# A change to a kernel

A Trainium2 kernel in raw Bass. Each change is traced through the code before it is run; then its result is given, and at the end why.

## The inputs

From the reference program:

~~~python
D_MODEL = 1024
BATCH = 1
SEQ = 1024
DEPTH = 1
CHUNK = 64
GDN_HEADS = 4
GDN_DK = 128
GDN_DV = 128
GDN_CONV = 4
SWA_Q_HEADS = 8
SWA_KV_HEADS = 2
SWA_HEAD_DIM = 64
WINDOW = 128
WIN_CHUNKS = WINDOW // CHUNK
D_MIX = GDN_HEADS * GDN_DV + SWA_Q_HEADS * SWA_HEAD_DIM
GDN_QKV = 2 * GDN_HEADS * GDN_DK + GDN_HEADS * GDN_DV
GDN_Z = GDN_HEADS * GDN_DV
SWA_Q = SWA_Q_HEADS * SWA_HEAD_DIM
SWA_KV = SWA_KV_HEADS * SWA_HEAD_DIM
D_PROJ = GDN_QKV + GDN_Z + 2 * GDN_HEADS + SWA_Q + 2 * SWA_KV
N_GROUPS = 4
EXPERTS_PER_GROUP = 4
N_EXPERTS = N_GROUPS * EXPERTS_PER_GROUP
TOP_K = 2
D_EXPERT = 256
EPS = 1e-6
kernel_name = "hybrid_gdn_swa_sink_hier_moe"
_drawn_inputs = setup_inputs
def setup_inputs(seed: int = 0) -> dict:
    key = jax.random.key(seed)
    ks = jax.random.split(key, 20)
    f32 = jnp.float32
    nrm = lambda k, shape, s: jax.random.normal(k, shape, f32) * s
    dt = jnp.exp(jax.random.uniform(ks[4], (DEPTH, GDN_HEADS), f32, np.log(1e-3), np.log(1e-1)))
    return {
        "x": jax.random.normal(ks[0], (BATCH, SEQ, D_MODEL), f32),
        "attn_norm_g": 1.0 + nrm(ks[1], (DEPTH, D_MODEL), 0.02),
        "w_in": nrm(ks[2], (DEPTH, D_MODEL, D_PROJ), D_MODEL ** -0.5),
        "conv_w": nrm(ks[3], (DEPTH, GDN_CONV, GDN_QKV), GDN_CONV ** -0.5),
        "gdn_a_log": jnp.log(jax.random.uniform(ks[5], (DEPTH, GDN_HEADS), f32, 1.0, 16.0)),
        "gdn_dt_bias": dt + jnp.log(-jnp.expm1(-dt)),
        "gdn_out_norm_g": 1.0 + nrm(ks[6], (DEPTH, GDN_DV), 0.02),
        "swa_q_norm_g": 1.0 + nrm(ks[7], (DEPTH, SWA_HEAD_DIM), 0.02),
        "swa_k_norm_g": 1.0 + nrm(ks[8], (DEPTH, SWA_HEAD_DIM), 0.02),
        "swa_sinks": nrm(ks[9], (DEPTH, SWA_Q_HEADS), 0.5),
        "w_out": nrm(ks[10], (DEPTH, D_MIX, D_MODEL), D_MIX ** -0.5),
        "ffn_norm_g": 1.0 + nrm(ks[11], (DEPTH, D_MODEL), 0.02),
        "w_group": nrm(ks[12], (DEPTH, D_MODEL, N_GROUPS), D_MODEL ** -0.5),
        "b_group": nrm(ks[13], (DEPTH, N_GROUPS), 0.01),
        "w_expert": nrm(ks[14], (DEPTH, D_MODEL, N_EXPERTS), D_MODEL ** -0.5),
        "b_expert": nrm(ks[15], (DEPTH, N_EXPERTS), 0.01),
        "w_gate_up": nrm(ks[16], (DEPTH, N_EXPERTS, D_MODEL, 2 * D_EXPERT), D_MODEL ** -0.5),
        "w_down": nrm(ks[17], (DEPTH, N_EXPERTS, D_EXPERT, D_MODEL), D_EXPERT ** -0.5),
    }
def setup_inputs(seed=0):
    import zlib
    import numpy as np
    out = dict(_drawn_inputs(seed))
    spreads = {}
    factors = {'attn_norm_g': 2.721,
     'gdn_out_norm_g': 13.13,
     'swa_q_norm_g': 8.0,
     'swa_k_norm_g': 8.0,
     'swa_sinks': 8.0,
     'b_group': 64.0,
     'b_expert': 64.0,
     'ffn_norm_g': 8.0}
    for name, (base, spread) in spreads.items():
        noise = np.random.default_rng([zlib.crc32(name.encode()), seed]).standard_normal(out[name].shape)
        drawn = base * np.exp(spread * noise) if base else spread * noise
        out[name] = __import__('jax').numpy.asarray(drawn.astype(out[name].dtype))
    for name, factor in factors.items():
        out[name] = (out[name] * factor).astype(out[name].dtype)
    return out
~~~

## The kernel

This version passes the check below. Parts that the changes do not touch are left out, as marked.

~~~python
from collections import namedtuple
from contextlib import ExitStack
import numpy as np
import concourse.bass as bass
from concourse import mybir
F32 = mybir.dt.float32
I32 = mybir.dt.int32
ALU = mybir.AluOpType
ACT = mybir.ActivationFunctionType
# ... lines 10 to 16 stand in the diff
KD = D // P
H = 4
HP = H * P
DPROJ = 2824
QH, KVH, DH = 8, 2, 64
GRP = QH // KVH
CH = 64
QK = (QH + KVH) * DH
Z0, AL0, BE0, SQ0 = 0, HP, HP + H, HP + 2 * H
SK0 = SQ0 + QH * DH
SV0 = SK0 + KVH * DH
TAIL = SV0 + KVH * DH
CHUNKS = [(0, 512), (512, 512), (1024, 512), (1536, 512), (2048, 512), (2560, 264)]
# ... lines 30 to 33 left out
GROUPS, EPG, NE, DE = 4, 4, 16, 256
NL = GROUPS + NE
TOPK = 2
SLOT_TILES = (TOPK * T - NE) // P + NE
LEVELS = [2, 4, 8, 16, 32, 64]
RSQRT_MAGIC = 0x5F3759DF
NSMALL = 15
VF, VS, VB, VL = 17, 12, 38, 12
BIG = 1e30
def build(nc, x, attn_norm_g, w_in, conv_w, a_log, dt_bias, out_norm_g, q_norm_g, k_norm_g, sinks,
          w_out, ffn_norm_g, w_group, b_group, w_expert, b_expert, w_gate_up, w_down, out, dbg=None):
    with ExitStack() as ctx:
        def sb(name, shape, dt=F32):
# ... lines 47 to 55 stand in the diff
        ones = sb("ones", [P])
        upper = sb("upper", [P])
        upper_strict = sb("upper_strict", [P])
        level_mask = sb("level_mask", [1 + len(LEVELS), P])
        gain1 = sb("gain1", [KD])
        gain2 = sb("gain2", [KD])
        cw = sb("cw", [KW, 3 * H])
        rows = sb("rows", [2 * DH + P + 3 * H + QH + NL])
        GQ, GO, DT, AL, SI, BL = np.cumsum([0, 2 * DH, P, H, H, QH]).tolist()
        gqk = rows[:, GQ:GQ + 2 * DH]
        g_out = rows[:, GO:GO + P]
        dtb = rows[:, DT:DT + H]
        neg_a = rows[:, AL:AL + H]
# ... lines 69 to 72 left out
        xt = sb("xt", [D])
# ... lines 74 to 94 left out
        S = sb("S", [H, P])
# ... lines 96 to 102 left out
        def part(*shape):
            n = int(np.prod(shape))
            a = free[:, taken[0]:taken[0] + n]
            taken[0] += n
            assert taken[0] <= KD * DPROJ
            if len(shape) == 2:
                return a.rearrange("p (a b) -> p a b", a=shape[0])
            if len(shape) == 3:
                return a.rearrange("p (a b c) -> p a b c", a=shape[0], b=shape[1])
            return a
        wgu = [part(KD, 2 * DE) for _ in range(2)]
        wdn = [part(DE // P, D) for _ in range(2)]
        hg = [part(D) for _ in range(2)]
        hgT = [part(KD, P) for _ in range(2)]
        yo = [part(D) for _ in range(2)]
        tnh, glu, gluT = part(DE), part(DE), part(DE // P, P)
        gmax, m1, m2, sump, gate1, gate2, seen = [part(NT) for _ in range(7)]
        og, es, e1, e2 = [part(NT, GROUPS) for _ in range(4)]
        ex = part(NT * GROUPS + NT)
        prod, pick1, pick2, both_picks = [part(NT, GROUPS, EPG) for _ in range(4)]
        run, slot = part(NT + 1, NE), part(NT, NE)
        over = part(NE, NT)
        tiles_of, tiles_to, base = part(NE), part(NE), part(NE)
        slots = part(TOPK * NT)
        slots_i, mod_i, div_i = [part(TOPK * NT).bitcast(I32) for _ in range(3)]
        mod_f, div_f = part(TOPK * NT), part(TOPK * NT)
        iota_i = part(P).bitcast(I32)
        iota_f, tok_f = part(P), part(NT)
        step_f = part(NT)
# ... lines 132 to 143 stand in the diff
        xr = sc[:, :, :].rearrange("p h n -> p (h n)")
        yT, hT2, r, o, o2, kd = pT, pT, vt, X, Y, kn
        pm = [ctx.enter_context(nc.psum_tensor(f"pm{i}", [P, 512], F32)) for i in range(8)]
        def heads(bank, n=P):
            return bank[:, 0:4 * n].rearrange("p (h n) -> p h n", h=4)
        def wide(ap4, n=P):
            return ap4.unsqueeze(2).broadcast_to([P, ap4.shape[1], n])
        L = sems("gain1_loaded consts_loaded ident_made masks_made weights_ready dve_consts x_loaded xr_loaded mid_stored masked")
        w_loaded = [ctx.enter_context(nc.semaphore(f"w_loaded{c}")) for c in range(NC_)]
        wo_loaded = ctx.enter_context(nc.semaphore("wo_loaded"))
        F = sems("ssx_ready h_scaled h_turned hT_ready chunk_done chunk_copied turned ci_copied halo_ready conv_step"
                 " conv_done tanh_ready qkvT_ready sq_ready swa_squared swa_gained qkn_ready u_ready"
                 " exp_ready ln_ready la_ready tz_ready hz_ready gsz_ready front_step scale_step")
        B = sems("kv_turned small_done gi_done kn_ready vt_ready kn_turned knT_ready diff_ready dT_exp dT_ready"
                 " eg_ready kk_done qk_done aT_ready qkT_ready aTm_ready xT0_ready x0_turned x0_copied y_done"
                 " y_copied z_done zt_done x_updated xT_updated ks_done r_ready v0_done v_ready o2_done kd_ready s_done s_updated"
# ... lines 160 to 175 stand in the diff
            with eng.Fori(1, SLOT_TILES // 2 - 1) as u:
                step(2 * u + 1, 1, u)
                step(2 * u + 2, 0, u + 1)
# ... lines 179 to 184 stand in the diff
        def run_tiles(start, front, body, late, eng):
            start(0)
            front(0)
            body(0, 1, None, 2)
            with eng.Fori(1, NT - 2) as i:
                body(i, i + 1, i - 1, i + 2)
            body(NT - 2, NT - 1, NT - 3, None)
            body(NT - 1, None, NT - 2, None)
            late(NT - 1)
        @block.sync
        def _(sp):
            def col(ap1, n):
                return ap1.rearrange("(k p) -> p k", p=P)
# ... lines 198 to 213 left out
            sp.dma_start(xt[:, :], x[0, 0:P, :]).then_inc(L.x_loaded, 16)
            def load_w(c):
                c0, n = CHUNKS[c]
                sp.dma_start(w_sb[:, :, c0:c0 + n],
                             w_in[0, :, c0:c0 + n].rearrange("(k p) n -> p k n", p=P)).then_inc(w_loaded[c], 16)
            sp.dma_start(gain1[:, :], attn_norm_g[0].rearrange("(k p) -> p k", p=P),
                         allow_slow_non_contiguous=True).then_inc(L.gain1_loaded, 16)
            load_w(0)
            for dst, src in small:
                sp.dma_start(dst, src, allow_slow_non_contiguous=True).then_inc(L.consts_loaded, 16)
            def load_rest(t):
                load_w(1)
                load_w(2)
                load_x(1)
                for c in range(3, NC_):
                    load_w(c)
                sp.dma_start(wo_sb[:, :, :], w_out[0].rearrange("(k p) n -> p k n", p=P)).then_inc(wo_loaded, 16)
            def load_x(t):
                if later(t):
                    sp.wait_ge(F.h_turned, t)
# ... lines 234 to 240 stand in the diff
                if nn is not None:
                    load_x(nn)
                if pv is not None:
                    store(pv)
# ... lines 245 to 252 stand in the diff
                    return
                with sp.If(n_used > m):
                    whole()
                with sp.Else():
                    sign()
            def load_w1(m, b):
                e = sp.value_load(texp[0:1, bass.ds(m, 1)], min_val=0, max_val=NE - 1)
                def load(dst, src):
                    if not isinstance(m, int) or m > 1:
                        sp.wait_ge(M.gu_done, m - 1)
                    sp.dma_start(dst, src).then_inc(w1_loaded[b], 16)
                if_used(m, lambda: load(wgu[b], w_gate_up[0, bass.ds(e, 1)].rearrange("o (k p) n -> p (o k) n", p=P)),
                        lambda: load(wgu[b][0:1, 0, :], w_gate_up[0, 0, 0:1, :]))
            def load_w2(m, b):
                e = sp.value_load(texp[0:1, bass.ds(m, 1)], min_val=0, max_val=NE - 1)
                def load(dst, src):
                    if not isinstance(m, int) or m > 1:
                        sp.wait_ge(M.down_done, 2 * m - 2)
# ... lines 271 to 280 stand in the diff
            load_w2(0, 0)
            load_w1(1, 1)
            load_w2(1, 1)
            load_w1(2, 0)
# ... lines 285 to 303 stand in the diff
                return pe.matmul(o_, lhsT=l_, rhs=r_, start=start, stop=stop, skip_group_check=True)
            def turn(o_, in_):
                return pe.transpose(o_, in_, ident[:, :])
            def turn_h(t):
                pe.wait_ge(F.h_scaled, t + 1)
                if not isinstance(t, int) or t:
                    pe.wait_ge(F.chunk_copied, 6 * t)
                for k in range(KD):
                    ins = turn(pm[k // 4][:, (k % 4) * P:(k % 4 + 1) * P], xt[:, k * P:(k + 1) * P])
                ins.then_inc(F.h_turned, 1)
            def project(t, c):
                c0, n = CHUNKS[c]
                if c < 2:
# ... lines 317 to 325 left out
                for k in range(KD):
                    ins = mm(pm[BANK[c]][:, 0:n], hT[:, k, :], w_sb[:, k, c0:c0 + n], k == 0, k == KD - 1)
# ... lines 328 to 354 left out
            def out_half(t, n):
                pe.wait_ge(B.yT_ready, t + 1)
                for k in range(KD):
                    ins = mm(pm[6 + n][:, :], yT[:, k, :], wo_sb[:, k, n * 512:(n + 1) * 512], k == 0, k == KD - 1)
# ... lines 359 to 364 left out
            def logits(t):
                pe.wait_ge(B.hT2_ready, 2 * t + 2)
                for k in range(KD):
                    ins = mm(pm[6][:, 0:NL], hT2[:, k, :], w_rt[:, k, :], k == 0, k == KD - 1)
# ... lines 369 to 375 left out
            def body(t, nx, pv, nn):
                if not later(t):
                    pe.wait_ge(wo_loaded, 16)
                    pe.wait_ge(L.masks_made, 1)
                    pe.wait_ge(L.consts_loaded, 16 * NSMALL)
# ... lines 381 to 399 left out
                for h in range(H):
                    ins = mm(pm[5][:, h * P:(h + 1) * P], la[:, h:h + 1].broadcast_to([P, P]), upper[:, :])
                ins.then_inc(B.gi_done, 1)
                mm(pm[4][:, 8:8 + H], upper[:, :], la)
                mm(pm[4][:, 12:12 + H], ones[:, :], la)
                pe.wait_ge(F.sq_ready, t + 1)
                for h in range(2 * H):
                    ins = mm(pm[4][:, h:h + 1], ctmp[:, h, :], ones[:, 0:1])
# ... lines 408 to 418 left out
                for h in range(H):
                    ins = mm(pm[3][:, h * P:(h + 1) * P], knT[:, h, :], knT[:, h, :])
                ins.then_inc(B.kk_done, 1)
                pe.wait_ge(B.diff_ready, t + 1)
                for h in range(H):
                    ins = mm(pm[5][:, h * P:(h + 1) * P], knT[:, h, :], qkvT[:, h, :])
# ... lines 425 to 434 left out
                for l in range(n):
# ... lines 436 to 440 left out
                    for h in range(H):
                        ins = mm(pm[3][:, h * P:(h + 1) * P], aTm[:, l % 2, h, :], X[:, h, :])
                    ins.then_inc(B.y_done, 1)
                    if l == 0:
                        if later(t):
                            pe.wait_ge(B.s_updated, t)
                        for h in range(H):
                            ins = mm(pm[4][:, h * P:(h + 1) * P], knT[:, h, :], S[:, h, :])
# ... lines 449 to 475 left out
                    if l < n - 1:
                        for h in range(H):
                            ins = mm(pm[2][:, h * P:(h + 1) * P], XT[:, h, :], Y[:, h, :])
                    else:
                        for h in range(H):
                            ins = mm(pm[2][:, h * P:(h + 1) * P], qkvT[:, h, :], S[:, h, :])
# ... lines 482 to 484 left out
                    for h in range(H):
                        ins = mm(pm[5][:, h * P:(h + 1) * P], Y[:, h, :], XT[:, h, :])
                    ins.then_inc(B.zt_done, 1)
                    if l == 2:
                        pe.wait_ge(B.qT_ready, t + 1)
                        pe.wait_ge(B.kWin_ready, t + 1)
                        mm(pm[6][:, 0:P], ident[:, :], ident[:, :])
                        for kv in range(KVH):
                            for half in range(2):
# ... lines 494 to 496 left out
                                for g in range(GRP):
                                    ins = mm(pm[6 + kv][half * CH:(half + 1) * CH, g * P:(g + 1) * P],
# ... lines 499 to 502 left out
                for half in range(2):
                    for h in range(QH):
                        kv, g = h // GRP, h % GRP
                        ins = mm(pm[6 + kv][half * CH:(half + 1) * CH, g * (DH + 1):(g + 1) * (DH + 1)],
# ... lines 507 to 510 left out
                for h in range(H):
                    ins = mm(pm[3][:, h * P:(h + 1) * P], XT[:, h, :], r[:, h, :])
# ... lines 513 to 517 left out
                for h in range(H):
                    ins = mm(pm[5][:, h * P:(h + 1) * P], kd[:, h, :], V[:, h, :])
                ins.then_inc(B.s_done, 1)
                for h in range(H):
                    ins = mm(pm[4][:, h * P:(h + 1) * P], qkT[:, h, :], V[:, h, :])
                ins.then_inc(B.o2_done, 1)
                if nn is not None:
                    project(nn, 0)
            pe.wait_ge(L.ident_made, 1)
            run_tiles(start, front, body, late, pe)
            pe.wait_ge(R.picks, 1)
            picks = both_picks.rearrange("p t g e -> p (t g e)")
            mm(pm[0][:, 0:P], upper_strict[:, :], picks)
# ... lines 531 to 537 stand in the diff
            def if_used(m, products, nothing):
                if isinstance(m, int) and m < NE:
                    products()
                    return
                with pe.If(n_used > m):
                    products()
                with pe.Else():
                    nothing()
            def turn_rows(m, b, u):
                pe.wait_ge(gathered[b], 16 * u + 16)
                if later(m):
                    pe.wait_ge(M.hT_ready, 2 * m)
                for k in range(KD):
                    ins = turn(pm[k // 4][:, (k % 4) * P:(k % 4 + 1) * P], hg[b][:, k * P:(k + 1) * P])
                ins.then_inc(M.turned, 1)
            def gate_up(m, b, u):
                pe.wait_ge(M.hT_ready, 2 * m + 2)
                pe.wait_ge(w1_loaded[b], 16 * u + 16)
                def products():
                    for k in range(KD):
                        ins = mm(pm[2 + b][:, :], hgT[b][:, k, :], wgu[b][:, k, :], k == 0, k == KD - 1)
                    ins.then_inc(M.gu_done, 1)
                def nothing():
                    mm(pm[2 + b][:, 0:4], ident[:, :], ident[:, 0:4]).then_inc(M.gu_done, 1)
                if_used(m, products, nothing)
            def down(m, b, u):
                pe.wait_ge(M.glu_ready, m + 1)
                for k in range(DE // P):
                    ins = turn(pm[4][:, k * P:(k + 1) * P], glu[:, k * P:(k + 1) * P])
                ins.then_inc(M.glu_turned, 1)
                pe.wait_ge(w2_loaded[b], 16 * u + 16)
                if later(m):
                    pe.wait_ge(M.y0_ready, m)
                    pe.wait_ge(M.y1_ready, m)
                pe.wait_ge(M.gluT_ready, m + 1)
                def products():
                    for n in range(2):
                        for k in range(DE // P):
                            ins = mm(pm[6 + n][:, :], gluT[:, k, :], wdn[b][:, k, n * 512:(n + 1) * 512], k == 0,
                                     k == DE // P - 1)
                        ins.then_inc(M.down_done, 1)
                def nothing():
                    for n in range(2):
                        mm(pm[6 + n][:, 0:4], ident[:, :], ident[:, 0:4]).then_inc(M.down_done, 1)
                if_used(m, products, nothing)
            def step(m, b, u):
                if not isinstance(m, int) or m < SLOT_TILES - 1:
                    turn_rows(m + 1, 1 - b, u + b)
                gate_up(m, b, u)
                if later(m):
                    down(m - 1, 1 - b, u - 1 + b)
            turn_rows(0, 0, 0)
            run_slots(pe, step, lambda: down(SLOT_TILES - 1, 0, SLOT_TILES // 2))
        @block.scalar
        def _(act):
            def square_x(t):
                act.wait_ge(L.x_loaded, 16 * t + 16)
                act.activation(pT[:, :, :], xt[:, :].rearrange("p (k n) -> p k n", n=P), ACT.Square,
                               accum_out=fs[:, 0:1]).then_inc(F.ssx_ready, 1)
            def copy_chunk(t, c):
# ... lines 598 to 605 left out
                act.activation(dst, pm[BANK[c]][:, 0:n], ACT.Copy).then_inc(F.chunk_copied, 1)
            def copy_ci(t, j):
# ... lines 608 to 610 left out
                act.activation(ci[:, H * j:H * j + H, HALO:HALO + P], heads(pm[TURN_BANK[j]]), ACT.Copy).then_inc(F.ci_copied, 1)
            def gates(t):
# ... lines 613 to 616 left out
                act.activation(fs[:, 24:24 + H], tail[:, BE0:BE0 + H], ACT.Tanh, scale=0.5)
                if later(t):
                    act.wait_ge(B.ya_ready, t)
                act.activation(gsz[:, :, :], tail[:, Z0:Z0 + HP].rearrange("p (h n) -> p h n", h=H), ACT.Tanh,
                               scale=0.5).then_inc(F.tz_ready, 1)
# ... lines 622 to 633 left out
            def front(t):
                act.wait_ge(L.consts_loaded, 16 * NSMALL)
                act.activation(neg_a, neg_a, ACT.Exp).then_inc(L.weights_ready, 1)
                for c in range(3):
                    copy_chunk(t, c)
                act.wait_ge(L.masks_made, 1)
# ... lines 640 to 648 left out
            def copy_yT(t):
                act.wait_ge(B.y_turned, t + 1)
                act.activation(yT[:, 0:4, :], heads(pm[6]), ACT.Copy)
                act.activation(yT[:, 4:8, :], heads(pm[7]), ACT.Copy).then_inc(B.yT_ready, 1)
            def square_xm(t):
                act.wait_ge(B.xm_ready, 2 * t + 2)
                act.activation(y_mix[:, :], xr, ACT.Square, accum_out=bs[:, 88:89]).then_inc(B.ss2_ready, 1)
# ... lines 656 to 658 left out
            def body(t, nx, pv, nn):
# ... lines 660 to 667 left out
                act.activation(vt[:, :, :], heads(pm[3]), ACT.Copy).then_inc(B.vt_ready, 1)
# ... lines 669 to 672 left out
                act.activation(knT[:, :, :], heads(pm[2]), ACT.Copy).then_inc(B.knT_ready, 1)
# ... lines 674 to 677 left out
                act.activation(X[:, :, :], heads(pm[2]), ACT.Copy).then_inc(B.x0_copied, 1)
                for l in range(len(LEVELS)):
                    act.wait_ge(B.y_done, 6 * t + l + 1)
                    act.activation(Y[:, :, :], heads(pm[3]), ACT.Copy).then_inc(B.y_copied, 1)
# ... lines 682 to 684 left out
                    if l == 2:
                        act.wait_ge(B.swa_turned, t + 1)
                        act.activation(qT[:, :, :], heads(pm[6]), ACT.Copy).then_inc(B.qT_ready, 1)
                        act.wait_ge(B.kOld_ready, t + 1)
                        act.activation(kWin[:, 0:3:2, :], pm[7][:, 0:P].rearrange("p (a b) -> p a b", a=2),
                                       ACT.Copy).then_inc(B.kWin_ready, 1)
# ... lines 691 to 696 left out
                    if l == 4:
                        act.wait_ge(B.sc_ready, t + 1)
                        act.activation(sc[:, :, :], sc[:, :, :], ACT.Exp, scale=DH ** -0.5).then_inc(B.p_ready, 1)
                        act.activation(bs[:, 56:64], bs[:, 48:56], ACT.Exp, scale=DH ** -0.5).then_inc(B.sink_exp, 1)
                        ahead(4)
                act.wait_ge(B.p_turned, t + 1)
                act.activation(pT[:, 0:4, :], heads(pm[6]), ACT.Copy)
                act.activation(pT[:, 4:8, :], heads(pm[7]), ACT.Copy).then_inc(B.pT_ready, 1)
                ahead(5)
                if nx is not None:
                    swa_squares(nx)
                    silu(nx)
                    gates(nx)
                    squares(nx)
# ... lines 711 to 716 stand in the diff
                    act.wait_ge(M.glu_ready, m)
                act.activation(tnh, pm[2 + b][:, 0:DE], ACT.Tanh, scale=0.5).then_inc(M.tanh_ready, 1)
                if later(m):
                    copy_out(m - 1, 1 - b, u - 1 + b)
            def copy_out(m, b, u):
# ... lines 722 to 728 stand in the diff
            def stepper(sem, t, per):
                count = [0]
                def step(ins):
                    count[0] += 1
                    ins.then_inc(sem, 1)
                    v.wait_ge(sem, per * t + count[0])
                return step, count
            def rsqrt(step, y, a, tmp, src, scale):
                step(v.tensor_scalar(a, src, scale, EPS, ALU.mult, ALU.add))
                step(v.tensor_scalar(y.bitcast(I32), a.bitcast(I32), 1, None, ALU.logical_shift_right))
                step(v.tensor_scalar(y.bitcast(I32), y.bitcast(I32), -1, RSQRT_MAGIC, ALU.mult, ALU.add))
                for _i in range(3):
                    step(v.tensor_tensor(tmp, y, y, ALU.mult))
                    step(v.scalar_tensor_tensor(tmp, tmp, -0.5, a, ALU.mult, ALU.mult))
                    step(v.scalar_tensor_tensor(y, tmp, 1.5, y, ALU.add, ALU.mult))
            class Front:
# ... lines 745 to 748 left out
                def scale_x(self):
                    v.wait_ge(F.ssx_ready, self.t + 1)
                    rsqrt(self.scale_step, fs[:, 1:2], fs[:, 2:3], fs[:, 3:4], fs[:, 0:1], 1.0 / D)
                    v.tensor_scalar(xt[:, :], xt[:, :], fs[:, 1:2], None, ALU.mult).then_inc(F.h_scaled, 1)
                    assert self.scale_count[0] == VS, self.scale_count
                def copy_hT(self):
                    v.wait_ge(F.h_turned, self.t + 1)
                    if not later(self.t):
                        v.wait_ge(L.gain1_loaded, 16)
# ... lines 758 to 760 left out
                def gate_inputs(self):
                    v.wait_ge(F.chunk_copied, 6 * self.t + 5)
                    self.step(v.tensor_tensor(fs[:, 4:8], tail[:, AL0:AL0 + H], dtb, ALU.add))
                    self.step(v.tensor_scalar(fs[:, 12:16], fs[:, 4:8], 0.0, None, ALU.max))
                    v.scalar_tensor_tensor(fs[:, 8:12], fs[:, 12:16], -2.0, fs[:, 4:8], ALU.mult,
                                           ALU.add).then_inc(F.u_ready, 1)
                def gate_outputs(self):
                    v.wait_ge(F.ln_ready, self.t + 1)
                    self.step(v.tensor_scalar(fs[:, 4:8], fs[:, 4:8], 0.0, None, ALU.max))
                    self.step(v.tensor_tensor(fs[:, 16:20], fs[:, 16:20], fs[:, 4:8], ALU.add))
                    v.wait_ge(F.tz_ready, self.t + 1)
                    v.tensor_tensor(fs[:, 20:24], fs[:, 16:20], neg_a, ALU.mult)
                    v.tensor_scalar(fs[:, 28:32], fs[:, 24:28], 0.5, 0.5, ALU.mult, ALU.add).then_inc(F.la_ready, 1)
                    v.wait_ge(F.hz_ready, self.t + 1)
                    v.scalar_tensor_tensor(gsz[:, :, :], gsz[:, :, :], 1.0,
                                           tail[:, Z0:Z0 + HP].rearrange("p (h n) -> p h n", h=H),
                                           ALU.add, ALU.mult).then_inc(F.gsz_ready, 1)
                def attention_norm(self):
                    v.wait_ge(F.swa_squared, self.t + 1)
                    self.step(v.tensor_reduce(fs[:, 32:42], qkg[:, :, :], AX_X, ALU.add))
# ... lines 781 to 788 left out
                def silu(self):
                    v.wait_ge(F.tanh_ready, self.t + 1)
                    v.scalar_tensor_tensor(qkvT[:, :, :], ctmp[:, :, :], 1.0, cv[:, :, :], ALU.add,
# ... lines 792 to 796 left out
            def front(t):
                v.wait_ge(L.consts_loaded, 16 * NSMALL)
                v.wait_ge(L.weights_ready, 1)
# ... lines 800 to 802 left out
                v.tensor_scalar(cw[:, :, :], cw[:, :, :], 0.5, None, ALU.mult).then_inc(L.dve_consts, 1)
                v.wait_ge(L.dve_consts, 1)
                v.wait_ge(L.masks_made, 1)
# ... lines 806 to 814 left out
            class Late:
# ... lines 816 to 818 left out
                def add_x(self, n):
                    if n == 0:
                        v.wait_ge(L.xr_loaded, 16 * self.t + 16)
                    v.wait_ge(B.out_done, 2 * self.t + n + 1)
                    v.tensor_tensor(xr[:, 512 * n:512 * n + 512], xr[:, 512 * n:512 * n + 512], pm[6 + n][:, :],
                                    ALU.add).then_inc(B.xm_ready, 1)
                def norm(self):
                    v.wait_ge(B.ss2_ready, self.t + 1)
                    rsqrt(self.step, bs[:, 89:90], bs[:, 90:91], bs[:, 91:92], bs[:, 88:89], 1.0 / D)
                    v.tensor_scalar(y_mix[:, :], xr, bs[:, 89:90], None, ALU.mult).then_inc(B.hm_ready, 1)
# ... lines 829 to 834 left out
                def copy_logits(self):
                    v.wait_ge(B.logits_done, self.t + 1)
                    v.tensor_tensor(lg[:, bass.ds(self.t, 1), :], pm[6][:, 0:NL].unsqueeze(1), b_rt.unsqueeze(1),
                                    ALU.add).then_inc(B.lg_ready, 1)
# ... lines 839 to 845 left out
            def body(t, nx_, pv_, nn_):
# ... lines 847 to 888 left out
                for l in range(len(LEVELS)):
# ... lines 890 to 908 left out
                    if l == 2:
                        v.wait_ge(B.scores_done, t + 1)
                        if later(t):
                            v.wait_ge(L.mid_stored, 32 * t)
                        top = bs[:, 64:72]
                        for kv in range(KVH):
                            src = heads(pm[6 + kv])
                            if not later(t):
                                v.tensor_tensor(sc[:, 4 * kv:4 * kv + 4, :], src,
                                                key_mask[:, None, :].broadcast_to([P, GRP, P]),
                                                ALU.add).then_inc(L.masked, 1)
                                v.wait_ge(L.masked, kv + 1)
# ... lines 921 to 938 left out
                for kv in range(KVH):
                    ins = v.tensor_tensor(bs[:, 96 + 4 * kv:100 + 4 * kv], pv_out[kv][:, :, DH],
                                          bs[:, 56 + 4 * kv:60 + 4 * kv], ALU.add)
# ... lines 942 to 949 left out
                v.tensor_tensor(S[:, :, :], S[:, :, :], heads(pm[5]), ALU.add).then_inc(B.s_updated, 1)
                v.wait_ge(B.o2_done, t + 1)
                step(v.tensor_tensor(o[:, :, :], o[:, :, :], heads(pm[4]), ALU.add))
# ... lines 953 to 956 left out
                step(v.tensor_reduce(bs[:, 72:76], o2[:, :, :], AX_X, ALU.add))
# ... lines 958 to 970 left out
            v.wait_ge(R.iotas, 1)
            step, count = stepper(R.route_step, 0, 0)
# ... lines 973 to 984 left out
            tt(og, gl, over_last(gmax, GROUPS), ALU.is_equal)
            first_only(og)
            tt(prod, el, over_last(og, EPG), ALU.mult)
            step(v.tensor_reduce(es, prod.rearrange("p t g e -> p t e g"), AX_X, ALU.add))
            step(v.tensor_reduce(m1, es, AX_X, ALU.max))
            tt(e1, es, over_last(m1, EPG), ALU.is_equal)
            first_only(e1)
            step(v.scalar_tensor_tensor(es, e1, -BIG, es, ALU.mult, ALU.add))
            step(v.tensor_reduce(m2, es, AX_X, ALU.max))
            tt(e2, es, over_last(m2, EPG), ALU.is_equal)
            first_only(e2)
            v.tensor_tensor(ex[:, NT * GROUPS:], m2, m1, ALU.subtract).then_inc(R.exp_in, 1)
            for pick, e in ((pick1, e1), (pick2, e2)):
                tt(pick, over_last(og, EPG), e.unsqueeze(2).broadcast_to([P, NT, GROUPS, EPG]), ALU.mult)
            v.tensor_tensor(both_picks, pick1, pick2, ALU.add).then_inc(R.picks, 1)
            v.wait_ge(R.exp_out, 1)
            step(v.tensor_reduce(sump, ex[:, 0:NT * GROUPS].rearrange("p (t g) -> p t g", g=GROUPS), AX_X, ALU.add))
            step(v.scalar_tensor_tensor(sump, ex[:, NT * GROUPS:], 1.0, sump, ALU.add, ALU.mult))
            step(v.reciprocal(gate1, sump))
            tt(gate2, gate1, ex[:, NT * GROUPS:], ALU.mult)
            v.wait_ge(R.counts, 1)
            step(v.memset(run[:, 0, :], 0.0))
            tot = pm[0][:, P:2 * P].rearrange("p (t e) -> p t e", e=NE)
            for t in range(NT):
                tt(run[:, t + 1, :], tot[:, t, :], run[:, t, :], ALU.add)
            tt(slot, pm[0][:, 0:P].rearrange("p (t e) -> p t e", e=NE), run[:, 0:NT, :], ALU.add)
            tt(over, over_last(run[:, NT, :], NT), step_f.unsqueeze(1).broadcast_to([P, NE, NT]), ALU.is_gt)
            step(v.tensor_reduce(tiles_of, over, AX_X, ALU.add))
            step(v.tensor_tensor_scan(tiles_to, ones[:, 0:NE], tiles_of, 0.0, ALU.mult, ALU.add))
            tt(base, tiles_to, tiles_of, ALU.subtract)
            step(v.scalar_tensor_tensor(slot, base.unsqueeze(1).broadcast_to([P, NT, NE]), float(P), slot,
                                        ALU.mult, ALU.add))
            for c, pick in enumerate((pick1, pick2)):
                tt(prod, pick, slot.rearrange("p t (g e) -> p t g e", g=GROUPS), ALU.mult)
                step(v.tensor_reduce(slots[:, c * NT:(c + 1) * NT], prod.rearrange("p t g e -> p t (g e)"), AX_X, ALU.add))
            tt(past[0:1], tiles_to[0:1].unsqueeze(1).broadcast_to([1, SLOT_TILES + 1, NE]),
               over_last(iota_f[0:1, 0:SLOT_TILES + 1], NE), ALU.is_le)
            step(v.tensor_reduce(texp_f[0:1], past[0:1], AX_X, ALU.add))
            step(v.tensor_scalar(texp_f[0:1], texp_f[0:1], float(NE - 1), None, ALU.min))
            step(v.tensor_copy(texp[0:1], texp_f[0:1]))
            step(v.tensor_copy(used[0:1], tiles_to[0:1, NE - 1:NE]))
            step(v.tensor_copy(slots_i, slots))
            step(v.tensor_scalar(mod_i, slots_i, P - 1, None, ALU.bitwise_and))
            step(v.tensor_scalar(div_i, slots_i, P.bit_length() - 1, None, ALU.logical_shift_right))
            step(v.tensor_copy(mod_f, mod_i))
# ... lines 1030 to 1039 stand in the diff
                    if n == 0 and (not isinstance(m, int) or m > 1):
                        v.wait_ge(M.gu_done, m - 1)
                    v.tensor_tensor(hgT[b][:, 4 * n:4 * n + 4, :], heads(pm[n]), wide(gain2[:, 4 * n:4 * n + 4]),
                                    ALU.mult).then_inc(M.hT_ready, 1)
            def swiglu(m, b, u):
                v.wait_ge(M.tanh_ready, m + 1)
                if later(m):
                    v.wait_ge(M.glu_turned, m)
                v.scalar_tensor_tensor(tnh, tnh, 1.0, pm[2 + b][:, 0:DE], ALU.add, ALU.mult).then_inc(M.glu_step, 1)
                v.wait_ge(M.glu_step, m + 1)
                v.scalar_tensor_tensor(glu, tnh, 0.5, pm[2 + b][:, DE:2 * DE], ALU.mult, ALU.mult).then_inc(M.glu_ready, 1)
            def copy_out(m, b, u):
                v.wait_ge(M.glu_turned, m + 1)
                v.tensor_copy(gluT, pm[4][:, 0:DE].rearrange("p (k n) -> p k n", n=P)).then_inc(M.gluT_ready, 1)
# ... lines 1054 to 1060 stand in the diff
                if later(m):
                    copy_out(m - 1, 1 - b, u - 1 + b)
# ... lines 1063 to 1078 stand in the diff
            count = [0]
            def step(ins):
                count[0] += 1
                ins.then_inc(made, 1)
                g.wait_ge(made, count[0])
            def select(m, pattern, base, cm, op=ALU.is_ge, fill=0.0):
                step(g.affine_select(out=m, in_=m, pattern=pattern, compare_op=op, fill=fill, base=base,
                                     channel_multiplier=cm))
            step(g.memset(ones[:, :], 1.0))
            step(g.memset(ident[:, :], 0.0))
            g.affine_select(out=ident[:, :], in_=ident[:, :], pattern=[[-1, P]], compare_op=ALU.not_equal, fill=1.0,
                            base=0, channel_multiplier=1).then_inc(L.ident_made, 1)
            step(g.memset(upper[:, :], 1.0))
# ... lines 1092 to 1107 left out
            g.memset(ci[:, :, :], 0.0).then_inc(L.masks_made, 1)
            g.wait_ge(L.masks_made, 1)
            g.wait_ge(L.dve_consts, 1)
# ... lines 1111 to 1118 left out
            def conv(t):
# ... lines 1120 to 1123 left out
                for j in range(1, KW):
                    g.tensor_tensor(ctmp[:, :, :], ci[:, :, j:j + P], wide(cw[:, j, :]), ALU.mult).then_inc(F.conv_step, 1)
                    g.wait_ge(F.conv_step, (2 * KW - 3) * t + 2 * j - 1)
                    ins = g.tensor_tensor(cv, cv, ctmp[:, :, :], ALU.add)
# ... lines 1128 to 1156 left out
                copy(vWin[0:CH, 0, :, 0:DH], vin[0:CH]).then_inc(B.vWin_ready, 1)
                g.wait_ge(B.kn_ready, t + 1)
                g.wait_ge(B.eg_ready, t + 1)
                g.wait_ge(B.kn_turned, t + 1)
                g.tensor_tensor(kd[:, :, :], kn[:, :, :], wide(bs[:, 4:8]), ALU.mult).then_inc(B.kd_ready, 1)
                if nx is not None:
                    halo(nx)
                    conv(nx)
                    front_tail(nx)
            run_tiles(lambda t: None, front, body, lambda t: None, g)
            g.wait_ge(B.lg_ready, NT)
            step(g.iota(iota_i, [[1, P]], base=0, channel_multiplier=0))
            step(g.tensor_copy(iota_f, iota_i))
# ... lines 1170 to 1193 stand in the diff
def kernel(**inputs):
    import concourse.bacc as bacc
    from concourse.bass_utils import run_bass_kernel_spmd
    nc = bacc.Bacc("TRN2", target_bir_lowering=False, num_devices=1)
    arrays, args = {}, []
    for name in _INS:
# ... lines 1200 to 1205 stand in the diff
~~~

## The check

Each version is built for the chip and then run in the instruction-level simulator with its race detector on. The run must end, and the outputs must be finite and agree with the reference within bounds. A version can fail by a data race, a semaphore race, a deadlock, NaN or inf, wrong values, a read of memory that it has not written, or a refusal by the build. The simulator fills memory that was never written with NaN and refuses most reads of bytes that still belong to an earlier tile. The race detector takes semaphore waits and drains, with what follows from them, as order. Queue order serves between TensorE's matmuls and transposes, except in the row-tile case below; on another engine it does not order a compute instruction's write after an earlier compute instruction's read, whatever the distance. It also counts as data races, when nothing orders them, two engines on one PSUM bank and 32-partition quadrant, reads included; two matmuls from different row tiles of one tiling mode into one bank and quadrant; and two Pool instructions in which different Q7 cores both read or both write the same 16 partitions, the cores being counted from each operand's start partition. A wait on an engine's compute instruction covers its earlier compute instructions. Most reads of SBUF or PSUM bytes last written under another tensor's name are refused, padding included.

## Change 1, to the kernel above

~~~diff
--- before.py
+++ after.py
@@ -10,7 +10,6 @@
 AX_X = mybir.AxisListType.X
 P = 128
 EPS = 1e-6
-OUT_BUFS = 4
 D = 1024
 T = 1024
 NT = T // P
@@ -47,9 +46,7 @@
             return ctx.enter_context(nc.sbuf_tensor(name, [P] + shape, dt))
         def sems(names, about=""):
             return namedtuple("Signals", names)(*[ctx.enter_context(nc.semaphore(about + n)) for n in names.split()])
-        x_mid = nc.dram_tensor("x_mid", [T, D], F32).ap()
         h_mid = nc.dram_tensor("h_mid", [T, D], F32).ap()
-        y_slots = nc.dram_tensor("y_slots", [SLOT_TILES * P, D], F32).ap()
         w_sb = sb("w_sb", [KD, DPROJ])
         wo_sb = sb("wo_sb", [KD, D])
         ident = sb("ident", [P])
@@ -132,12 +129,10 @@
         past = part(SLOT_TILES + 1, NE)
         texp_f, texp = part(SLOT_TILES + 1), part(SLOT_TILES + 1).bitcast(I32)
         used = part(1).bitcast(I32)
-        idx = part(SLOT_TILES + 1).bitcast(I32)
+        idx, idx_out = [part(SLOT_TILES + 1).bitcast(I32) for _ in range(2)]
+        slot_gate, spill, spill_row = part(SLOT_TILES + 1), part(SLOT_TILES + 1), part(1)
         hot_mod = [hgT[u // 8].rearrange("p k n -> p (k n)")[:, (u % 8) * P:(u % 8 + 1) * P] for u in range(TOPK * NT)]
-        hot_div = yo[0][:, 0:TOPK * NT * 32].rearrange("p (u m) -> p u m", m=32)
-        out_a, out_b = [[wgu[b][:, 2 * i:2 * i + 2, :].rearrange("p k n -> p (k n)") for i in range(OUT_BUFS)]
-                        for b in range(2)]
-        x_all = wo_sb
+        hot_div = yo[0][:, 0:TOPK * NT * 64].rearrange("p (u c m) -> p u c m", c=2, m=32)
         y_mix = sb("y_mix", [D])
         sc = sb("sc", [QH, P])
         pT = sb("pT", [QH, P])
@@ -160,16 +155,12 @@
                  " o_ready ya_ready swa_turned qT_ready kWin_ready kOld_ready vOld_ready vWin_ready scores_done"
                  " top_found sc_ready p_ready p_turned pT_ready pv_done sink_in sink_exp yb_ready y_turned yT_ready out_done"
                  " xm_ready ss2_ready hm_ready hm_turned hT2_ready logits_done lg_ready back_step late_step")
-        R = sems("iotas route_step exp_in exp_out picks counts hots idx_summed idx_ready ready", "route_")
+        R = sems("iotas route_step exp_in exp_out picks counts hots idx_summed idx_gather idx_ready ready", "route_")
         M = sems("turned hT_ready gu_done tanh_ready glu_step glu_ready glu_turned gluT_ready down_done"
-                 " y0_ready y1_ready half_summed summed", "slots_")
+                 " y0_ready y1_ready", "slots_")
         gathered, w1_loaded, w2_loaded, y_stored = [
             [ctx.enter_context(nc.semaphore(f"{n}{b}")) for b in range(2)]
             for n in "gathered w1_loaded w2_loaded y_stored".split()]
-        a_loaded, b_loaded = [[ctx.enter_context(nc.semaphore(f"{n}{b}")) for b in range(OUT_BUFS)]
-                              for n in ("a_loaded", "b_loaded")]
-        x_all_loaded = ctx.enter_context(nc.semaphore("x_all_loaded"))
-        out_stored = ctx.enter_context(nc.semaphore("out_stored"))
         def run_slots(eng, step, last):
             for m in range(3):
                 step(m, m % 2, m // 2)
@@ -179,6 +170,8 @@
             step(SLOT_TILES - 2, 1, SLOT_TILES // 2 - 1)
             step(SLOT_TILES - 1, 0, SLOT_TILES // 2)
             last()
+        def gate_of(m):
+            return slot_gate[:, bass.ds(m, 1)]
         block = ctx.enter_context(nc.Block())
         def later(t):
             return not isinstance(t, int) or t > 0
@@ -234,7 +227,7 @@
                     sp.dma_start(xt[:, :], x[0, bass.ts(t, P), :]).then_inc(L.x_loaded, 16)
             def store(t):
                 sp.wait_ge(B.xm_ready, 2 * t + 2)
-                sp.dma_start(x_mid[bass.ts(t, P), :], xr).then_inc(L.mid_stored, 16)
+                sp.dma_start(out[bass.ts(t, P), :], xr).then_inc(L.mid_stored, 16)
                 sp.wait_ge(B.hm_ready, t + 1)
                 sp.dma_start(h_mid[bass.ts(t, P), :], y_mix[:, :]).then_inc(L.mid_stored, 16)
             def body(t, nx, pv, nn):
@@ -245,8 +238,6 @@
                 sp.wait_ge(B.p_turned, t + 1)
                 sp.dma_start(xr, x[0, bass.ts(t, P), :]).then_inc(L.xr_loaded, 16)
             run_tiles(lambda t: None, load_rest, body, store, sp)
-            sp.wait_ge(L.mid_stored, 32 * NT)
-            sp.dma_start(x_all[:, :, :], x_mid.rearrange("(t p) d -> p t d", p=P)).then_inc(x_all_loaded, 16)
             def if_used(m, whole, sign):
                 if isinstance(m, int) and m < NE:
                     whole()
@@ -271,10 +262,6 @@
                     sp.dma_start(dst, src).then_inc(w2_loaded[b], 16)
                 if_used(m, lambda: load(wdn[b], w_down[0, bass.ds(e, 1)].rearrange("o (k p) n -> p (o k) n", p=P)),
                         lambda: load(wdn[b][0:1, 0, :], w_down[0, 0, 0:1, :]))
-            def store_y(m, b):
-                sp.wait_ge(M.y0_ready, m + 1)
-                sp.wait_ge(M.y1_ready, m + 1)
-                sp.dma_start(y_slots[bass.ts(m, P), :], yo[b]).then_inc(y_stored[b], 16)
             sp.wait_ge(R.ready, 1)
             n_used = sp.value_load(used[0:1, 0:1], min_val=0, max_val=SLOT_TILES)
             load_w1(0, 0)
@@ -285,19 +272,9 @@
             with sp.Fori(0, SLOT_TILES // 2 - 1) as u:
                 load_w1(2 * u + 3, 1)
                 load_w2(2 * u + 2, 0)
-                store_y(2 * u, 0)
                 load_w1(2 * u + 4, 0)
                 load_w2(2 * u + 3, 1)
-                store_y(2 * u + 1, 1)
             load_w2(SLOT_TILES - 1, 0)
-            for m in range(SLOT_TILES - 3, SLOT_TILES):
-                store_y(m, m % 2)
-            for b in range(2):
-                sp.wait_ge(y_stored[b], 16 * ((SLOT_TILES + 1 - b) // 2))
-            for t in range(NT):
-                sp.wait_ge(M.summed, t + 1)
-                sp.dma_start(out[0, t * P:(t + 1) * P, :], x_all[:, t, :]).then_inc(out_stored, 16)
-            sp.wait_ge(out_stored, 16 * NT)
         @block.tensor
         def _(pe):
             def mm(o_, l_, r_, start=True, stop=True):
@@ -531,7 +508,7 @@
             mm(pm[0][:, P:2 * P], ones[:, :], picks).then_inc(R.counts, 1)
             for u in range(TOPK * NT):
                 pe.wait_ge(R.hots, u + 1)
-                ins = mm(pm[1][:, 0:32], hot_mod[u], hot_div[:, u, :], u == 0, u == TOPK * NT - 1)
+                ins = mm(pm[5][:, 0:64], hot_mod[u], hot_div[:, u, :, :], u == 0, u == TOPK * NT - 1)
             ins.then_inc(R.idx_summed, 1)
             pe.wait_ge(R.ready, 1)
             n_used = pe.value_load(used[0:1, 0:1], min_val=0, max_val=SLOT_TILES)
@@ -711,6 +688,7 @@
             run_tiles(square_x, front, body, late, act)
             act.wait_ge(R.exp_in, 1)
             act.activation(ex, ex, ACT.Exp).then_inc(R.exp_out, 1)
+            act.wait_ge(R.idx_ready, 1)
             def step(m, b, u):
                 act.wait_ge(M.gu_done, m + 1)
                 if later(m):
@@ -722,7 +700,7 @@
                 act.wait_ge(M.down_done, 2 * m + 2)
                 if not isinstance(u, int) or u > 0:
                     act.wait_ge(y_stored[b], 16 * u)
-                act.activation(yo[b][:, 512:], pm[7][:, :], ACT.Copy).then_inc(M.y1_ready, 1)
+                act.activation(yo[b][:, 512:], pm[7][:, :], ACT.Copy, scale=gate_of(m)).then_inc(M.y1_ready, 1)
             run_slots(act, step, lambda: copy_out(SLOT_TILES - 1, 0, SLOT_TILES // 2))
         @block.vector
         def _(v):
@@ -1030,10 +1008,17 @@
             v.tensor_copy(div_f, div_i).then_inc(R.ready, 1)
             v.wait_ge(R.ready, 1)
             for u in range(TOPK * NT):
-                v.tensor_scalar(hot_mod[u], iota_f, mod_f[:, u:u + 1], tok_f[:, u % NT:u % NT + 1], ALU.is_equal, ALU.mult)
-                v.tensor_scalar(hot_div[:, u, :], iota_f[:, 0:32], div_f[:, u:u + 1], None, ALU.is_equal).then_inc(R.hots, 1)
+                gate = (gate1, gate2)[u // NT][:, u % NT:u % NT + 1]
+                v.tensor_scalar(hot_mod[u], iota_f, mod_f[:, u:u + 1], None, ALU.is_equal)
+                v.tensor_scalar(hot_div[:, u, 0, :], iota_f[:, 0:32], div_f[:, u:u + 1], tok_f[:, u % NT:u % NT + 1],
+                                ALU.is_equal, ALU.mult)
+                v.tensor_scalar(hot_div[:, u, 1, :], iota_f[:, 0:32], div_f[:, u:u + 1], gate,
+                                ALU.is_equal, ALU.mult).then_inc(R.hots, 1)
             v.wait_ge(R.idx_summed, 1)
-            v.tensor_copy(idx, pm[1][:, 0:32]).then_inc(R.idx_ready, 1)
+            v.tensor_copy(idx, pm[5][:, 0:32]).then_inc(R.idx_gather, 1)
+            step(v.tensor_copy(slot_gate, pm[5][:, 32:64]))
+            step(v.tensor_scalar(spill, slot_gate, 0.0, spill_row, ALU.is_equal, ALU.mult))
+            v.tensor_tensor(idx_out, spill, pm[5][:, 0:32], ALU.max).then_inc(R.idx_ready, 1)
             def copy_rows(m, b, u):
                 v.wait_ge(M.turned, m + 1)
                 for n in range(2):
@@ -1054,7 +1039,7 @@
                 v.wait_ge(M.down_done, 2 * m + 1)
                 if not isinstance(u, int) or u > 0:
                     v.wait_ge(y_stored[b], 16 * u)
-                v.tensor_copy(yo[b][:, 0:512], pm[6][:, :]).then_inc(M.y0_ready, 1)
+                v.tensor_scalar(yo[b][:, 0:512], pm[6][:, :], gate_of(m), None, ALU.mult).then_inc(M.y0_ready, 1)
             def step_m(m, b, u):
                 if not isinstance(m, int) or m < SLOT_TILES - 1:
                     copy_rows(m + 1, 1 - b, u + b)
@@ -1063,16 +1048,6 @@
                 swiglu(m, b, u)
             copy_rows(0, 0, 0)
             run_slots(v, step_m, lambda: copy_out(SLOT_TILES - 1, 0, SLOT_TILES // 2))
-            v.wait_ge(x_all_loaded, 16)
-            for t in range(NT):
-                i, k = t % OUT_BUFS, 16 * (t // OUT_BUFS) + 16
-                v.wait_ge(a_loaded[i], k)
-                v.scalar_tensor_tensor(x_all[:, t, :], out_a[i], gate1[:, t:t + 1], x_all[:, t, :], ALU.mult,
-                                       ALU.add).then_inc(M.half_summed, 1)
-                v.wait_ge(M.half_summed, t + 1)
-                v.wait_ge(b_loaded[i], k)
-                v.scalar_tensor_tensor(x_all[:, t, :], out_b[i], gate2[:, t:t + 1], x_all[:, t, :], ALU.mult,
-                                       ALU.add).then_inc(M.summed, 1)
         @block.gpsimd
         def _(g):
             made = ctx.enter_context(nc.semaphore("pool_made"))
@@ -1170,24 +1145,33 @@
             step(g.iota(iota_i[:, 0:NT], [[P, NT]], base=0, channel_multiplier=0))
             step(g.tensor_copy(step_f, iota_i[:, 0:NT]))
             step(g.iota(iota_i[:, 0:NT], [[P, NT]], base=0, channel_multiplier=1))
-            g.tensor_copy(tok_f, iota_i[:, 0:NT]).then_inc(R.iotas, 1)
-            g.wait_ge(L.mid_stored, 32 * NT)
-            g.wait_ge(R.idx_ready, 1)
-            for m in range(SLOT_TILES):
+            step(g.tensor_copy(tok_f, iota_i[:, 0:NT]))
+            step(g.iota(iota_i[:, 0:1], [[0, 1]], base=T, channel_multiplier=1))
+            g.tensor_copy(spill_row, iota_i[:, 0:1]).then_inc(R.iotas, 1)
+            def gather(m):
                 if m > 1:
                     g.wait_ge(M.turned, m - 1)
                 g.indirect_dma_start(hg[m % 2], None, h_mid,
                                      bass.IndirectOffsetOnAxis(idx[:, m:m + 1], 0)).then_inc(gathered[m % 2], 16)
+            def scatter(m):
+                g.wait_ge(M.y0_ready, m + 1)
+                g.wait_ge(M.y1_ready, m + 1)
+                if m:
+                    g.wait_ge(y_stored[(m - 1) % 2], 16 * ((m - 1) // 2 + 1))
+                g.indirect_dma_start(out, bass.IndirectOffsetOnAxis(idx_out[:, m:m + 1], 0), yo[m % 2], None,
+                                     compute_op=ALU.add).then_inc(y_stored[m % 2], 16)
+            g.wait_ge(L.mid_stored, 32 * NT)
+            g.wait_ge(R.idx_gather, 1)
+            gather(0)
+            gather(1)
+            gather(2)
+            g.wait_ge(R.idx_ready, 1)
+            for m in range(SLOT_TILES):
+                if m + 3 < SLOT_TILES:
+                    gather(m + 3)
+                scatter(m)
             for b in range(2):
                 g.wait_ge(y_stored[b], 16 * ((SLOT_TILES + 1 - b) // 2))
-            for t in range(NT):
-                i = t % OUT_BUFS
-                if t >= OUT_BUFS:
-                    g.wait_ge(M.summed, t - OUT_BUFS + 1)
-                g.indirect_dma_start(out_a[i], None, y_slots,
-                                     bass.IndirectOffsetOnAxis(slots_i[:, t:t + 1], 0)).then_inc(a_loaded[i], 16)
-                g.indirect_dma_start(out_b[i], None, y_slots,
-                                     bass.IndirectOffsetOnAxis(slots_i[:, NT + t:NT + t + 1], 0)).then_inc(b_loaded[i], 16)
 _INS = ["x", "attn_norm_g", "w_in", "conv_w", "gdn_a_log", "gdn_dt_bias", "gdn_out_norm_g", "swa_q_norm_g",
         "swa_k_norm_g", "swa_sinks", "w_out", "ffn_norm_g", "w_group", "b_group", "w_expert", "b_expert",
         "w_gate_up", "w_down"]
@@ -1200,6 +1184,6 @@
         a = np.ascontiguousarray(inputs[name])
         arrays[f"in_{name}"] = a
         args.append(nc.dram_tensor(f"in_{name}", a.shape, mybir.dt.from_np(a.dtype), kind="ExternalInput").ap())
-    out = nc.dram_tensor("out", [1, T, D], F32, kind="ExternalOutput").ap()
+    out = nc.dram_tensor("out", [T + P, D], F32, kind="ExternalOutput").ap()
     build(nc, *args, out)
-    return run_bass_kernel_spmd(nc, [arrays], core_ids=[0]).results[0]["out"]
+    return run_bass_kernel_spmd(nc, [arrays], core_ids=[0]).results[0]["out"][:T].reshape(1, T, D)
~~~

### Trace

1. The hunks, in diff order.
 - `OUT_BUFS`, `x_mid` and `y_slots` go.
 - `idx_out`, `slot_gate`, `spill` and `spill_row` are added; `hot_div` widens to 64 columns per u; `out_a`, `out_b` and `x_all` go.
 - Semaphore `idx_gather` is added; `half_summed`, `summed`, `a_loaded`, `b_loaded`, `x_all_loaded` and `out_stored` go. `gate_of` is new.
 - SP: xr is stored to `out` instead of `x_mid`; the x_all load, `store_y` and the final output stores go.
 - PE: the index matmuls write pm[5][:, 0:64].
 - ACT: a wait on `idx_ready`, and the gate as scale in `copy_out`.
 - DVE: new one-hots, idx, gate and spill; gated yo; the final sum goes.
 - Pool: `spill_row`, gathers run ahead, scatters accumulate into `out`, the last gathers go.
 - Host: `out` becomes [T + P, D]; the result is sliced to T rows.

2. Space. SLOT_TILES = (2048 - 16)//128 + 16 = 31. Parts through `yo` take 18432 words, through `gluT` 19200, through the four pick arrays 19936, through `over` 20336, through `step_f` 20752, `past` 21264, `texp` 21328, `used` 21329, the two idx arrays 21393, and the last three 21458. The assertion allows 8 * 2824 = 22592. `hot_div` needs 16 * 64 = 1024 columns, exactly `yo[0]`.

3. Does ACT overwrite `yo[0][:, 512:]` while PE still reads `hot_div`? ACT waits `R.idx_ready`, which DVE raises after `v.wait_ge(R.idx_summed, 1)`. PE has finished the 16 matmuls by then. The same wait orders `slot_gate` before ACT reads it. DVE's own copy into `yo[0]` follows `idx_summed` as well, and so do its writes of `hgT`, which hold `hot_mod`.

4. Bank 5. DVE's last reads of pm[5] precede R.hots, which PE awaits. ACT does not read pm[5]. Gathers may now start while DVE still reads pm[5]; PE then writes banks 0, 1, 2, 3, 4, 6, 7 only. No bank collision arises, and the move away from pm[1] is what gives this.

5. Index values. Slot s gives mod as the lhsT column and div as the rhs column, so output row p, column d holds the token in columns 0:32 and the gate in 32:64. The first matmul has start=True over all 64 columns. A filled slot has one nonzero contribution, an empty slot has token 0 and gate 0. For an empty slot `spill` = 1 * (1024 + p), and max with 0 gives 1024 + p. For a filled slot spill is 0 and max gives the token. Token 0 with a nonzero gate gives row 0. All are below 1152, so no index is out of range.

6. Are the indices of one scatter unique? The Trainium skill's DMA page says repeated destinations in one accumulating scatter lose additions. A tile belongs to one expert, e1 and e2 differ, so a token appears at most once; spill rows differ by p. Across tiles both can repeat, and scatter(m) waits `y_stored[(m-1)%2]`: m=1 needs y_stored[0] at 16, m=2 needs y_stored[1] at 16, m=30 needs y_stored[1] at 16*15 = 240. Each accumulate is therefore alone in flight.

7. Base values of `out`. SP's stores of xr reach mid_stored; Pool waits 32*8 = 256 before anything else, and this total admits no early pass. Rows 0 to 1023 are written before any accumulate.

8. Gather progress. gather(0) and gather(1) are free, gather(2) waits turned 1. At m=0 gather(3) waits turned 2, which is turn_rows(1), issued by PE in step 0 from a gather already issued. At m=14 gather(17) waits turned 16, turn_rows(15), in PE step 14, which needs old scatters only. At m=27 gather(30) waits turned 29; m=28 to 30 gather nothing. hg[(m+3)%2] was last read by turn_rows(m+1), exactly the wait. No cycle is found.

9. yo reuse. For m = 2u + b, both copiers wait y_stored[b] >= 16u: m=2 waits 16, m=16 waits 128, m=30 waits 240. The scatter waits y0_ready and y1_ready at m+1, so both halves have landed. Pool's final waits are 16*16 for b=0 and 16*15 for b=1, matching 16 and 15 tiles.

10. Operands. Two pointer scalars `div_f` and `gate` are both fp32. `spill` mixes an immediate and a [P, 1] pointer. `tensor_tensor` for `idx_out` has one PSUM input. `gate_of(m)` with a loop register becomes a scalar pointer at a dynamic column; the rhs `hot_div[:, u, :, :]` is 3-D against a 2-D output of 64 elements. Whether the builder objects to either is not settled by printed lines. The step waits cover `slot_gate` and `spill`; the Pool steps cover `iota_i` reuse, and `spill_row` carries R.iotas.

11. Unused tiles. `nothing()` writes only four columns of pm[6] and pm[7]; the rest are finite stale values, and gate 0 makes them zero.

12. Who writes rows 1024 to 1151 of `out` before the first scatter reads them? The only plain writes are `out[bass.ts(t, P), :]` with t from 0 to 7, which end at row 1023. No memset or DMA touches the added P rows. An accumulating DMA reads its destination and writes it later, by the skill's DMA page. There are 31*128 = 3968 slots and 2048 picks, so 1920 slots are empty on any routing. Each such slot does out[1024+p] += 0, with out[1024+p] never written.

13. With never-written memory filled with NaN, NaN + 0 is NaN, and it is stored into the tensor `out`. The host slice `[:T]` hides the rows from the return value, but not from the simulator's own handling of the DMA or of the output tensor. A zero-filled output buffer would make this harmless, yet nothing printed gives that.

14. Weighing. Ordering, indices, banks and counts hold. The unwritten spill rows are met on every schedule, at the first scatter with an empty slot. The dynamic pointer scalars are a lesser risk at build. The forecast is NaN from the accumulate onto unwritten rows, with the reading of those bytes as its other name.

Verdict before the run: it produces NaN or inf (chance of passing: 37 in 100).

### Result

The version passed the check. It also gave the right result on a Trainium2 chip.

## Why change 1 passed

A near version failed with a data race:

~~~text
PsumBankConflict: PSUM bank conflict (core 0): PE WRITE(pm1) and the earlier DVE READ(pm1) both use PSUM bank 1, partitions 0-31, and nothing orders them: the earlier instruction is DVE instruction #1198 and engine PE is only synchronized with DVE instructions through #1195.
Prior Instruction I-4096 : DVE TensorTensor wait:S[route_route_step]>=67 out=[dt.int32@w_sb_set+21361:[[22592, 128], [1, 32]]] in=[dt.float32@w_sb_set+21425:[[22592, 128], [1, 32]], dt.float32@pm1_set:[[512, 128], [1, 32]]] op=AluOpType.max  update:S[route_idx_ready]++1
[cut]
~~~

From that version to this one:

~~~diff
--- before.py
+++ after.py
@@ -509,5 +509,5 @@
             for u in range(TOPK * NT):
                 pe.wait_ge(R.hots, u + 1)
-                ins = mm(pm[1][:, 0:64], hot_mod[u], hot_div[:, u, :, :], u == 0, u == TOPK * NT - 1)
+                ins = mm(pm[5][:, 0:64], hot_mod[u], hot_div[:, u, :, :], u == 0, u == TOPK * NT - 1)
             ins.then_inc(R.idx_summed, 1)
             pe.wait_ge(R.ready, 1)
@@ -1016,8 +1016,8 @@
                                 ALU.is_equal, ALU.mult).then_inc(R.hots, 1)
             v.wait_ge(R.idx_summed, 1)
-            v.tensor_copy(idx, pm[1][:, 0:32]).then_inc(R.idx_gather, 1)
-            step(v.tensor_copy(slot_gate, pm[1][:, 32:64]))
+            v.tensor_copy(idx, pm[5][:, 0:32]).then_inc(R.idx_gather, 1)
+            step(v.tensor_copy(slot_gate, pm[5][:, 32:64]))
             step(v.tensor_scalar(spill, slot_gate, 0.0, spill_row, ALU.is_equal, ALU.mult))
-            v.tensor_tensor(idx_out, spill, pm[1][:, 0:32], ALU.max).then_inc(R.idx_ready, 1)
+            v.tensor_tensor(idx_out, spill, pm[5][:, 0:32], ALU.max).then_inc(R.idx_ready, 1)
             def copy_rows(m, b, u):
                 v.wait_ge(M.turned, m + 1)
~~~

The weakest point is the early release of the gathers. `idx_gather` is raised by the first copy out of the index bank, while two DVE instructions still read that bank: the `slot_gate` copy and the `ALU.max` into `idx_out`. Pool then runs `gather(0)`, and `turn_rows(0)` on PE waits only for `gathered[0]`. Its transposes write `pm[k // 4]`, banks 0 and 1.

In the near version the index sums lay in `pm[1]`. The message names that pair: PE's write of pm1 against the earlier DVE `TensorTensor ... op=AluOpType.max`, instruction #1198, with PE synchronized only through #1195. #1195 is likely the `idx` copy, three DVE instructions earlier.

Here `mm(pm[5][:, 0:64], ...)` and all three DVE reads use bank 5. The slot phase on PE writes banks 0 and 1 (`turn_rows`), 2 and 3 (`gate_up`), 4, 6 and 7 (`down`), never 5. The deciding rule is the check's, and the message's: two engines on one bank and quadrant need an order. The PSUM page says such a collision is a hardware error too. Before the change `v.tensor_copy(idx, pm[1][:, 0:32])` was the only read, and it raised the `idx_ready` that the gathers awaited. The near version on a chip: not run.

The trace in hindsight. Step 4 had found the real risk and closed it correctly. Steps 13 and 14 went wrong. Step 12 is right that no printed line fills rows 1024 to 1151 and that 3968 - 2048 = 1920 slots are empty. Step 13 then assumed that NaN there would count as the failure. The printed code limits the damage: a filled slot's `idx_out` is its token, an empty slot's is 1024 + p, so the accumulates on the added rows never reach rows below T, and `results[0]["out"][:T].reshape(1, T, D)` returns only those rows. Step 13 quoted the slice but set it aside for "the simulator's own handling", without a line that makes the extra rows an output of the check.

Whether the output buffer starts as zeros or as NaN is not shown by the pass; either fits it. The near version's message names a PSUM conflict and does not mention these rows. The counts in steps 2, 6, 8 and 9 hold. The message's offsets 21361 and 21425 agree with step 2's sum for `idx_out` and `spill`.

To carry over. When a change lets later work start after the first of several reads of a PSUM bank, list every bank that the released work writes or reads and compare it with the reads still to come. Where padding rows absorb dummy accumulates, trace whether any returned row can depend on them before ranking their unwritten contents as a failure.
